# A change to a kernel

A Trainium2 kernel in raw Bass. Each change is traced through the code before it is run; then its result is given, and at the end why.

## The inputs

From the reference program:

~~~python
D_MODEL = 1024
BATCH = 1
SEQ = 512
DEPTH = 1
CHUNK = 64
N_MEM = 256
D_MIX = D_MODEL
D_RNN = D_MIX // 2
D_ATT = D_MIX - D_RNN
N_RNN_BLOCKS = 8
RNN_BLOCK = D_RNN // N_RNN_BLOCKS
CONV_WIDTH = 4
RG_LRU_C = 8.0
N_ATT_HEADS = 8
ATT_HEAD_DIM = D_ATT // N_ATT_HEADS
LEFT_CHUNKS = 8
BAND = (LEFT_CHUNKS + 1) * CHUNK
REL_CLIP = 128
N_XHEADS = 4
XHEAD_DIM = D_MODEL // N_XHEADS
N_GROUPS = 4
EXPERTS_PER_GROUP = 8
N_EXPERTS = N_GROUPS * EXPERTS_PER_GROUP
TOP_K = 2
D_EXPERT = D_MODEL // 2
MOE_BLOCK = 128
D_IN_PROJ = 2 * D_RNN + 3 * D_ATT
EPS = 1e-6
NEG_INF = -1e30
DEPTH_2 = 2
GRID_W = 64
D_MIX_2 = D_MODEL
GROUP_W = D_MIX_2 // 4
HEAD_DIM = 64
CONV_A_WIDTH = 31
GQA_HEADS = GROUP_W // HEAD_DIM
GQA_KV_HEADS = 2
CHUNK_2 = 128
SGU_GROUPS = GROUP_W // HEAD_DIM
SGU_GROUP_DIM = GROUP_W // SGU_GROUPS
MLA_HEADS = GROUP_W // HEAD_DIM
MLA_Q_LORA = 3 * D_MODEL // 16
MLA_KV_LORA = D_MODEL // 8
MLA_NOPE = 64
MLA_ROPE = 32
MLA_V = GROUP_W // MLA_HEADS
Q_BLOCK = 128
def setup_inputs(seed=0):
    out = dict(first_inputs(seed))
    for name, value in second_inputs(seed + 1).items():
        if name != "x":
            out[name + "_2"] = value
    return out
def setup_inputs(seed=0):
    import zlib
    import numpy as np
    out = dict(_drawn_inputs(seed))
    spreads = {}
    factors = {'rnn_ba': 5.763,
     'rnn_bx': 4.884,
     'gn_rnn_w': 2.887,
     'gn_att_w': 2.697,
     'ln2_w': 8.0,
     'mem_norm_w': 5.959,
     'router_group_b': 4.363,
     'router_expert_b': 5.729,
     'final_norm_w': 2.753,
     'conv_a_b_2': 8.0,
     'ln_a_g_2': 8.0,
     'ln_a_b_2': 8.0,
     'qk_norm_q_2': 8.0,
     'qk_norm_k_2': 8.0,
     'sgu_ln_g_2': 8.0,
     'sgu_ln_b_2': 8.0,
     'sgu_b_2': 8.0,
     'mla_q_norm_2': 8.0,
     'mla_kv_norm_2': 8.0,
     'ffn_conv_b_2': 6.622}
    for name, (base, spread) in spreads.items():
        noise = np.random.default_rng([zlib.crc32(name.encode()), seed]).standard_normal(out[name].shape)
        drawn = base * np.exp(spread * noise) if base else spread * noise
        out[name] = jnp.asarray(drawn.astype(out[name].dtype))
    for name, factor in factors.items():
        out[name] = (out[name] * factor).astype(out[name].dtype)
    return out
~~~

## The kernel

This version passes the check below. Parts that the changes do not touch are left out, as marked.

~~~python
from contextlib import ExitStack
import numpy as np
import concourse.bass as bass
from concourse import mybir
F32 = mybir.dt.float32
F32R = mybir.dt.float32r
U32 = mybir.dt.uint32
ALU = mybir.AluOpType
ACT = mybir.ActivationFunctionType
AX = mybir.AxisListType
P = 128
T = 512
TT = T // P
D = 1024
DC = D // P
MEM = 256
HALF = 512
HC = HALF // P
# ... lines 19 to 42 left out
PARTS = ((0, 8), (8, 14), (14, FC))
# ... lines 44 to 50 left out
COLS1 = [("ln1", DC), ("conv_w", CONV * HC), ("conv_b", HC), ("ba", HC), ("bx", HC), ("lam", HC),
         ("gn_rnn", HC), ("gn_att", HC), ("ln2", DC), ("mem", DC), ("ln3", DC), ("final", DC),
         ("lnin_g", DC), ("lnin_b", DC)]
COLS2 = [("ca_w", CONVA * GC), ("ca_b", GC), ("la_g", GC), ("la_b", GC), ("qn", 1), ("kn", 1),
         ("sg_g", GC), ("sg_b", GC), ("mq", 2), ("mkv", 1), ("mix_g", DC), ("mix_b", DC),
         ("fc_w", 3 * 2 * FC), ("fc_b", 2 * FC), ("ffn_g", DC), ("ffn_b", DC)]
C1, N1 = layout(COLS1)
C2, N2 = layout(COLS2)
CONSTS = [("ident", P), ("ones", P), ("lower", P), ("pair", P), ("perm", P), ("perm32", P), ("desc", EPG), ("count", P), ("tok", 2 * TT)]
CK, NK = layout(CONSTS)
A_V, A_XK, A_XV, A_XQ = 16, 24, 32, 40
# ... lines 62 to 67 stand in the diff
    def do(self, ins):
        self.n += 1
        ins.then_inc(self.own, 1)
        self.last = (self.own, self.n)
        return self.last
    def tell(self, ins, sem, base=0):
        self.told[sem.name] = self.told.get(sem.name, 0) + 1
        ins.then_inc(sem, 1)
        self.last = (sem, base + self.told[sem.name])
        return self.last
    def wait(self, step=None):
        sem, n = step or self.last
        self.eng.wait_ge(sem, n)
def build(nc, A, out):
    with ExitStack() as ctx:
        def sb(name, shape, dt=F32):
            return ctx.enter_context(nc.sbuf_tensor(name, shape, dt))
        def sem(name):
            return ctx.enter_context(nc.semaphore(name))
        bank = [ctx.enter_context(nc.psum_tensor(f"bank{i}", [P, T], F32)) for i in range(8)]
        with ExitStack() as places:
# ... lines 89 to 91 left out
            WHL = [place(f"split_weights{i}", [P, 2, 8, 256]) for i in range(2)]
# ... lines 93 to 99 left out
        S = sb("S", [P, FC, T])
        H = sb("H", [P, DC, T])
        MKV = sb("MKV", [P, 8, T])
        QKVG = sb("QKVG", [P, 16, T])
        X = sb("X", [P, DC, T])
# ... lines 105 to 110 left out
        stats = sb("stats", [P, 4, 32])
# ... lines 112 to 122 left out
        KM = MKV[:, 0:4, :].rearrange("p a (b m) -> p (a b) m", m=MEM)
        VM = MKV[:, 4:8, :].rearrange("p (a b) n -> p a (b n)", a=2)
        XR, XC, RG, IG, AD = (S[:, 4 * i:4 * i + 4, :] for i in range(5))
        MT = AUX[:, 0:4, :].rearrange("p a (b m) -> p (a b) m", m=MEM)
        MLO, MHI = (AUXR[:, 4 * i:4 * i + 4, :].rearrange("p a (b m) -> p (a b) m", m=MEM) for i in range(2))
        MSQ = S[:, 16:20, :].rearrange("p a (b m) -> p (a b) m", m=MEM)
        MSUM, MRSTD = S[:, 20, 0:MEM], S[:, 21, 0:MEM]
        LN1, HN = [S[:, c, :] for c in range(DC)], S[:, 8:16, :]
        BIAS = H[:, :, :]
        MIX, MIXL = AUXR[:, 0:8, :], [SP[:, c, :] for c in (16, 17, 18, 19, 4, 5, 6, 7)]
        add_base = {2 * DC: 10, 3 * DC: 16}
        s_const = sem("const_landed")
        s_x = [sem(f"x_or_y_landed{i}") for i in range(4)]
        s_mem = sem("mem_landed")
        s_gates = sem("gate_weights_landed")
        s_biasd = sem("bias_dma")
        s_bias = sem("bias_and_iota_ready")
# ... lines 140 to 152 stand in the diff
        ext = sb("ext", [P, NEXT])
        ext_dram = nc.dram_tensor("ext_scratch", (HEADS, NEXT), F32).ap()
        ext_copies = nc.dram_tensor("ext_copies", (P, HEADS, NEXT), F32).ap()
        att_cfg = []
        def halves(j, t):
            return [(2 * j + i, slice(64 * i, 64 * i + 64), slice(t * P, (t + 1) * P)) for i in range(2)]
        pairs = []
        for j in range(HEADS // 2):
            for t in range(TT):
                keys = (t + 1) * P
                pairs.append(dict(
                    j=j, t=t, keys=keys,
                    scores=[(Q[r, j, tt], K[r, j, 0:keys]) for h, r, tt in halves(j, t)],
                    bias=[H[:, h, T - keys:T] for h, r, tt in halves(j, t)],
                    values=[(r, lambda kt, h=h: V[:, kt, h * 64:(h + 1) * 64]) for h, r, tt in halves(j, t)]))
        att_cfg.append(dict(pairs=pairs, depth=1, sems=att, dest=lambda c: S[:, 12 + c, :]))
        units = []
        QX = QKVG[:, 0:8, :]
        for h in range(XHEADS):
            for t in range(TT):
                units.append(dict(
                    scores=[(QX[:, 2 * h + c, t * P:(t + 1) * P], KM[:, 2 * h + c, :]) for c in range(2)],
                    keys=MEM, t=t, bias=None, pt=h % 2,
                    values=[(5 + c, slice(0, P), lambda kt, f=(2 * h + c) * P: VM[:, kt, f:f + P]) for c in range(2)],
                    out=[(2 * h, 5), (2 * h + 1, 6)] if t == TT - 1 else []))
        att_cfg.append(dict(units=units, sems=att, base=(HEADS * TT, HEADS // 2), dest=lambda c: XH[:, c, :], scale=float(D // XHEADS) ** -0.5))
        SS = S[:, 0:4, :]
# ... lines 180 to 200 left out
        def rt(*dims):
# ... lines 202 to 204 left out
            half, at = divmod(rt_at[0], T)
# ... lines 206 to 240 left out
        def as_f32(a):
            return a.bitcast(F32)
# ... lines 243 to 269 left out
        def moe_sync(sp):
            sp.wait_ge(wl_done, UA)
# ... lines 272 to 295 left out
        def moe_gpsimd(pool, st):
# ... lines 297 to 302 left out
            def gather(i, index):
                pool.indirect_dma_start(XB[i], None, rows_dram, bass.IndirectOffsetOnAxis(index, 0), bounds_check=T - 1, oob_is_err=False).then_inc(xb_landed[i], 16)
# ... lines 305 to 317 left out
        def moe_tensor(pe):
# ... lines 319 to 361 left out
            def down(i, s, first, to=2):
                for k in range(HC):
                    for h in range(2):
                        half = h if first else 1 - h
# ... lines 366 to 454 left out
        def moe_vector(dve, st):
# ... lines 456 to 493 left out
            step(dve.tensor_tensor(flat_tok, flat_hots, const("tok", 2 * TT)[:, :, None].to_broadcast([P, 2 * TT, EXPERTS]), ALU.mult))
            dve.wait_ge(routed, 2)
            before = bank[6][:, 0:TT * EXPERTS].rearrange("p (t n) -> p t n", n=EXPERTS)
# ... lines 497 to 550 left out
                step(dve.tensor_tensor(tok_more, hot_more, const("tok", 2 * TT)[:, :, None].to_broadcast([P, 2 * TT, 16]), ALU.mult))
# ... lines 552 to 555 left out
            def build(i, tok):
                return dve.tensor_scalar(SPREAD[i], IOTA, tok, None, ALU.is_equal).then_inc(c_built, 1)
            def y_low(p, of=2):
                r, other = slice(SLOT * p, SLOT * p + SLOT), slice(SLOT * (1 - p), SLOT * (1 - p) + SLOT)
                dve.tensor_tensor(YL[r, 0:512], bank[of][r, :], as_f32(YH[r, 0:512]), ALU.subtract)
                return dve.tensor_tensor(YL[r, 512:1024], bank[of][other, :], as_f32(YH[r, 512:1024]), ALU.subtract).then_inc(ys_laid, 1)
# ... lines 562 to 647 left out
        def moe_scalar(act, st):
# ... lines 649 to 663 left out
            def lay_x(i):
                act.activation(XBT[i], bank[4][:, :].rearrange("p (c s) -> p c s", s=SLOT), ACT.Copy).then_inc(x_laid, 1)
            def gate():
                act.activation(SG, bank[6][SLOT:P, :], ACT.Silu).then_inc(sg_done, 1)
            def lay_product(i):
                act.activation(AT[i], bank[5][:, 0:256].rearrange("p (c s) -> p c s", s=SLOT), ACT.Copy).then_inc(a_laid, 1)
            def lay_y(p, of=2):
                r, other = slice(SLOT * p, SLOT * p + SLOT), slice(SLOT * (1 - p), SLOT * (1 - p) + SLOT)
                act.activation(YH[r, 0:512], bank[of][r, :], ACT.Copy)
                act.activation(YH[r, 512:1024], bank[of][other, :], ACT.Copy).then_inc(ys_laid, 1)
# ... lines 674 to 680 left out
            for b in range(EXPERTS):
# ... lines 682 to 685 left out
                if b == EXPERTS - 1:
                    for g in range(UA, UA + 2):
                        act.dma_start(raw_half(g).rearrange("p k n -> p (k n)"), unit_source(g)).then_inc(half_landed[g % 2], 16)
# ... lines 689 to 742 left out
        SUM = sum_sq
# ... lines 744 to 758 left out
        g_sq, g_stat, g_rstd, g_n, g_turned, g_rot = (sem(f"gqa_{n}") for n in ("squared", "stat", "rstd", "normed", "turned", "rotated"))
        m_sq, m_stat, m_rstd, m_n, m_turned, m_rot = (sem(f"mla_{n}") for n in ("squared", "stat", "rstd", "normed", "turned", "rotated"))
        mix_done, oc_done, oa_done, mix_high, mix_low = sem("sgu_mixed"), sem("o_c_done"), sem("o_a_done"), sem("mix_high"), sem("mix_low")
        r_done, r_free = sem("layer_res_done"), sem("layer_res_added")
        half_landed = [sem(f"half_slot_landed{i}") for i in range(2)]
        wh_done, wl_done, xh_done = sem("weights_high"), sem("weights_low"), sem("x_high")
        xl_done, ph_done, pl_done = sem("x_low"), sem("product_high"), sem("product_low")
        f_done, f_free, f_silu, f_act = sem("up_tiles"), sem("up_tiles_convolved"), sem("silu_ready"), sem("ffn_product")
        latt = {k: sem(f"{k}_layer") for k in ("scored", "shifted", "expd", "normed", "turned", "laid", "summed", "att_out", "att_low")}
# ... lines 768 to 785 left out
        for p, (lo, hi) in enumerate(PARTS):
# ... lines 787 to 801 left out
        a_used += [(sem_, base + 2 * u + 2) for sem_, base in ((res_done, 0), (tile_done, A_XQ), (res_done, DC)) for u in range(4)]
        assert len(a_used) == UA
        def unit_used(g):
            l, kind, a, b = units[g]
            if kind == "stage":
                return a_used[g]
            if kind == "in":
                return t_done, tile_no(l, IN_UNITS[a][-1]) + 1
            if kind == "out":
                return r_done, l * NR_DONE + 2 * a + 2
            n = g - UA - l * NU - NF
            if kind == "up":
                return f_done, l * 2 * FC + 2 * ups.index(n) + 2
            return r_done, l * NR_DONE + DC + 2 * downs.index(n) + 2
# ... lines 816 to 821 left out
        def unit_source(g):
# ... lines 823 to 831 left out
            lo, hi = PARTS[a]
            return A["ffn_w_down"][l, :, 4 * lo * 256 + b * (hi - lo) * 256:4 * lo * 256 + (b + 1) * (hi - lo) * 256]
        def raw_half(g):
            return ring[0][:, 4 * (g % 2):4 * (g % 2) + 4, :].rearrange("p a (b n) -> p (a b) n", n=256)[:, 0:k_chunks(g), :]
# ... lines 836 to 852 left out
        l_cfg = dict(pairs=l_pairs, depth=2, sems=latt, dest=lambda c: XH[:, att_chunk[c], :], low=True)
        def layer_sync(sp):
# ... lines 855 to 858 left out
            for l in range(L2):
# ... lines 860 to 867 left out
                for g in range(4):
                    src = A["sgu_b"][l, g:g + 1, :]
                    sp.dma_start(sgb[64 * (g % 2):64 * (g % 2) + 64, g // 2, :], src.to_broadcast([64, P])).then_inc(s_small, 16)
                for g in range(UA + l * NU, UA + (l + 1) * NU):
                    if g >= UA + 2:
                        sp.wait_ge(wl_done, g - 1)
                        sp.dma_start(raw_half(g).rearrange("p k n -> p (k n)"), unit_source(g)).then_inc(half_landed[g % 2], 16)
            for c in range(0, DC, 2):
                sp.wait_ge(ln_ready, (2 * L2 - 1) * DC + c + 2)
                sp.dma_start(out.rearrange("(k p) t -> p k t", p=P)[:, c:c + 2, :], X[:, c:c + 2, :]).then_inc(s_out, 16)
            sp.wait_ge(s_out, 16 * DC // 2)
        def layer_gpsimd(pool, st):
            for l in range(L2):
# ... lines 881 to 892 left out
                for kv in range(2):
                    half = 1 - kv
                    pool.dma_start(K2[64 * half:64 * half + 64, kv, :], KG[64 * kv:64 * kv + 64, :]).then_inc(keys_landed, 16)
# ... lines 896 to 904 left out
        def layer_tensor(pe):
            pe.wait_ge(s_tab, 16)
            for l in range(L2):
# ... lines 908 to 921 left out
                def in_unit(a):
                    g = UA + l * NU + a
                    pe.wait_ge(wl_done, g + 1)
# ... lines 925 to 975 left out
                for half, name in enumerate(("vf0", "vf1")):
                    acc = free_tile(name)
                    for t in range(2):
                        tok = slice((2 * half + t) * P, (2 * half + t + 1) * P)
# ... lines 980 to 1029 left out
                for m in range(N_OUT):
                    g = UA + l * NU + N_IN + m
                    pe.wait_ge(wl_done, g + 1)
# ... lines 1033 to 1054 left out
                def layernorm(use, a, b, last_add):
# ... lines 1056 to 1059 left out
                    pe.matmul(acc[:, :], ones, X[:, DC - 1, :], start=False, stop=True).then_inc(ln_stat, 1)
# ... lines 1061 to 1066 left out
                for n, (kind, a, b) in enumerate(ffn):
                    g = UA + l * NU + NF + n
                    ks = k_chunks(g)
                    pe.wait_ge(wl_done, g + 1)
# ... lines 1071 to 1103 left out
        def unit_low(dve, st, g):
            ks, nc_ = k_chunks(g), unit_cols(g)
            w = WHL[g % 2]
            dve.wait_ge(wh_done, g + 1)
            st.tell(dve.tensor_tensor(w[:, 1, 0:ks, 0:nc_], raw_half(g)[:, :, 0:nc_], as_f32(w[:, 0, 0:ks, 0:nc_]), ALU.subtract), wl_done)
        def unit_high(act, st, g):
            ks, nc_ = k_chunks(g), unit_cols(g)
            act.wait_ge(half_landed[g % 2], 16 * (g // 2 + 1))
            if g >= 2:
                act.wait_ge(*unit_used(g - 2))
            st.tell(act.activation(WHL[g % 2][:, 0, 0:ks, 0:nc_], raw_half(g)[:, :, 0:nc_], ACT.Copy), wh_done)
# ... lines 1115 to 1120 left out
        def layer_vector(dve, st):
# ... lines 1122 to 1139 left out
            def normed(use, a, b, g, low=None, bias=None):
# ... lines 1141 to 1158 left out
            for l in range(L2):
# ... lines 1160 to 1169 left out
                def conv(a, b):
                    for n in range(a, b):
                        i = order[n]
                        for c in range(GC):
                            o = i - CONVA // 2
                            w = col2(l, "ca_w", i * GC + c)
                            lo, hi = max(0, -o), T - max(0, o)
# ... lines 1177 to 1272 left out
                def convolve(j, m):
# ... lines 1274 to 1276 left out
                    src, dst = bank[n % 4], QKVG[:, b, :]
# ... lines 1278 to 1313 left out
        def layer_scalar(act, st):
# ... lines 1315 to 1319 left out
            def normed(use, a, b, unit, split=True):
# ... lines 1321 to 1323 left out
                st.do(act.activation(rstd[:, :], rstd[:, :], ACT.Ln, bias=eps[:, 1:2])); st.wait()
                st.tell(act.activation(rstd[:, :], rstd[:, :], ACT.Exp, scale=-0.5), ln_rstd)
                def bias(c):
# ... lines 1327 to 1344 left out
            for l in range(L2):
                g0 = UA + l * NU
                act.wait_ge(s_small, 16 * 9 * (l + 1))
                def evac(name, *parts, func=ACT.Copy):
                    act.wait_ge(t_done, tile_no(l, name) + 1)
                    for i, (dst, rows) in enumerate(parts):
                        ins = act.activation(dst, tile_bank(l, name)[rows, :], func)
                        st.tell(ins, t_free) if i == len(parts) - 1 else st.do(ins)
# ... lines 1353 to 1378 left out
                def roots(stat, done, before, rs, scales, banks):
                    for i, (r, s, b) in enumerate(zip(rs, scales, banks)):
                        act.wait_ge(stat, before + i + 1)
# ... lines 1382 to 1390 left out
                def small_mean2(sems, a, r):
                    act.wait_ge(sems["stat"], 2 * l + 1)
                    st.tell(act.activation(r, bank[a][:, :], ACT.Square, scale=1.0 / GW), sems["mean2"])
                def small_root(sems, r, k=None):
# ... lines 1395 to 1400 left out
                    st.tell(act.activation(r, r, ACT.Exp, scale=-0.5), sems["rstd"])
# ... lines 1402 to 1479 left out
        def _(sp):
            for i in range(4):
                sp.dma_start(X[:, 2 * i:2 * i + 2, :].rearrange("p a t -> p (a t)"), A["xT"][:, 2 * T * i:2 * T * (i + 1)]).then_inc(s_x[i], 16)
            sp.dma_start(konst[:, :], A["konst"]).then_inc(s_const, 16)
            sp.dma_start(cols[:, :], A["cols"]).then_inc(s_const, 16)
            for g in range(UA):
                if g >= 2:
                    sp.wait_ge(wl_done, g - 1)
                sp.dma_start(raw_half(g).rearrange("p k n -> p (k n)"), unit_source(g)).then_inc(half_landed[g % 2], 16)
# ... lines 1489 to 1493 left out
                if g == 28:
                    sp.wait_ge(att["scored"], 48)
                    load_expert(sp, EWD[0], "expert_down_w", 0, d_landed[0])
                    sp.wait_ge(att["summed"], 48)
# ... lines 1498 to 1503 left out
        def _(pool):
# ... lines 1505 to 1508 left out
            for g, w in enumerate(("rnn_wa", "rnn_wx")):
                for half in range(2):
                    pool.dma_start(gatew[64 * half:64 * half + 64, g, :, 64 * half:64 * half + 64],
                                   A[w].rearrange("(c h) i o -> h i c o", h=2)[half]).then_inc(s_gates, 16)
# ... lines 1513 to 1519 left out
            pool.wait_ge(tile_done, 4)
            pool.dma_start(ext_copies, bass.AP(ext_dram.tensor, 0, [[0, P], [NEXT, HEADS], [1, NEXT]])).then_inc(s_biasd, 16)
            pool.wait_ge(s_biasd, 48)
            pool.wait_ge(tile_done, A_XK)
# ... lines 1524 to 1528 left out
        def pe_pairs(pe, cfg, l, first=None, fill=None):
            s, pairs = cfg["sems"], cfg["pairs"]
            before, outs = 2 * len(pairs) * l, len(pairs) // TT * l
            for step in range(len(pairs) + 2):
                p = step
                if p < len(pairs):
                    x = pairs[p]
                    if first:
                        first("scores", p)
                    for i, (q, k) in enumerate(x["scores"]):
                        if p >= cfg["depth"]:
                            pe.wait_ge(s["shifted"], before + 2 * (p - cfg["depth"]) + i + 1)
                        pe.matmul(bank[2 * (p % cfg["depth"]) + i][:, 0:x["keys"]], q, k, start=True, stop=True).then_inc(s["scored"], 1)
                p = step - 2
                if 0 <= p:
                    x = pairs[p]
                    t = slice(x["t"] * P, (x["t"] + 1) * P)
                    if first:
                        first("values", p)
                    pe.wait_ge(s["laid"], before + 2 * p + 2)
                    if x["t"] == 0 and x["j"] >= 2:
                        pe.wait_ge(s["att_out"], outs + x["j"] - 1)
                        if "low" in cfg:
                            pe.wait_ge(s["att_low"], outs + x["j"] - 1)
                    last = x["keys"] // P - 1
                    for kt in range(last + 1):
                        for i, (r, v) in enumerate(x["values"]):
                            mm = pe.matmul(bank[7 - x["j"] % 2][r, t], v(kt), PT[:, i, kt, t], start=(kt == 0), stop=(kt == last))
                            if kt == last:
                                mm.then_inc(s["summed"], 1)
                if fill:
                    fill(step)
                p = step - 1
                if 0 <= p < len(pairs):
                    x = pairs[p]
                    if first:
                        first("turn", p)
                    for i in range(2):
                        u = 2 * p + i
                        pe.wait_ge(s["normed"], before + u + 1)
                        if p:
                            pe.wait_ge(s["laid"], before + u - 1)
                        for kt in range(x["keys"] // P):
                            mm = pe.transpose(bank[4 + i][:, kt * P:(kt + 1) * P], SS[:, u % 4, kt * P:(kt + 1) * P], ident)
                        mm.then_inc(s["turned"], 1)
        def dve_pairs(dve, st, cfg, l, inside=None, low=None):
            s = cfg["sems"]
            before, outs = 2 * len(cfg["pairs"]) * l, len(cfg["pairs"]) // TT * l
            def out_low(j):
                dve.wait_ge(s["att_out"], outs + j + 1)
                dst, high = low(j)
                st.tell(dve.tensor_tensor(dst, bank[7 - j % 2][:, :], high, ALU.subtract), s["att_low"])
            for p, x in enumerate(cfg["pairs"]):
                n = x["keys"]
                for i in range(2):
                    u = 2 * p + i
                    dve.wait_ge(s["scored"], before + u + 1)
                    if p >= 2:
# ... lines 1587 to 1595 stand in the diff
                for i in range(2):
                    u = 2 * p + i
                    dve.wait_ge(s["expd"], before + u + 1)
                    st.do(dve.reciprocal(stats[:, 2, u:u + 1], stats[:, 1, u:u + 1]))
                    st.wait()
                    st.tell(dve.tensor_scalar(SS[:, u % 4, 0:n], SS[:, u % 4, 0:n], stats[:, 2, u:u + 1], None, ALU.mult), s["normed"])
                if inside:
                    inside(p)
                if low and p >= TT + 2 and (p - 2) % TT == 0:
                    out_low((p - 2) // TT - 1)
            if low:
                out_low(len(cfg["pairs"]) // TT - 1)
        def act_pairs(act, st, cfg, l, inside=None):
            s, pairs = cfg["sems"], cfg["pairs"]
            before = 2 * len(pairs) * l
            for step in range(len(pairs) + 2):
                p = step
                if p < len(pairs):
# ... lines 1614 to 1622 stand in the diff
                    n = x["keys"]
                    for i in range(2):
                        u = 2 * p + i
                        act.wait_ge(s["turned"], before + u + 1)
                        if p >= TT:
                            act.wait_ge(s["summed"], before + u - 2 * TT + 1)
                        st.tell(act.activation(PT[:, i, 0:n // P, x["t"] * P:(x["t"] + 1) * P],
                                               bank[4 + i][:, 0:n].rearrange("p (k t) -> p k t", t=P), ACT.Copy), s["laid"])
                p = step - 2
                if 0 <= p and pairs[p]["t"] == TT - 1:
                    act.wait_ge(s["summed"], before + 2 * p + 2)
                    j = pairs[p]["j"]
                    st.tell(act.activation(cfg["dest"](j), bank[7 - j % 2][:, :], ACT.Copy), s["att_out"])
                if inside and step < len(pairs):
# ... lines 1637 to 1642 left out
        def pe_attention(pe, cfg, fill):
            s, units = cfg["sems"], cfg["units"]
            before, outs = cfg["base"]
            for step in range(len(units) + 3):
                fill(step)
                u = step
                if u < len(units):
                    x = units[u]
                    if u >= 3:
                        pe.wait_ge(s["shifted"], before + u - 2)
                    for i, (q, k) in enumerate(x["scores"]):
                        mm = pe.matmul(bank[u % 3][:, 0:x["keys"]], q, k, start=(i == 0), stop=(i == len(x["scores"]) - 1))
                    mm.then_inc(s["scored"], 1)
                u = step - 2
                if 0 <= u < len(units):
                    x = units[u]
                    pe.wait_ge(s["normed"], before + u + 1)
                    if u >= 2:
                        pe.wait_ge(s["laid"], before + u - 1)
                    for kt in range(x["keys"] // P):
                        mm = pe.transpose(bank[3 + u % 2][:, kt * P:(kt + 1) * P], SS[:, u % 3, kt * P:(kt + 1) * P], ident)
                    mm.then_inc(s["turned"], 1)
                for u in cross_values(step):
                    x = units[u]
                    t = slice(x["t"] * P, (x["t"] + 1) * P)
                    pe.wait_ge(s["laid"], before + u + 1)
# ... lines 1669 to 1674 left out
                    mm.then_inc(s["summed"], 1)
        def dve_attention(dve, st, cfg, fill):
            s, units = cfg["sems"], cfg["units"]
            before, outs = cfg["base"]
            def out_low(h):
                for c, b in units[TT * h + TT - 1]["out"]:
                    dve.wait_ge(s["att_out"], outs + c + 1)
                    st.tell(dve.tensor_tensor(SP[:, 12 + c, :], bank[b][:, :], as_f32(XH[:, c, :]), ALU.subtract), cross_low)
            for step in range(len(units) + 1):
                fill(step)
                u = step
                if u < len(units):
                    x = units[u]
                    n = x["keys"]
                    dve.wait_ge(s["scored"], before + u + 1)
                    if u >= 3:
                        dve.wait_ge(s["turned"], before + u - 2)
                    if x["bias"]:
                        aux, h = x["bias"]
                        st.tell(dve.tensor_tensor(SS[:, u % 3, 0:n], bank[u % 3][:, 0:n], aux[:, h, T - n:T], ALU.add), s["shifted"])
                        st.wait()
                        st.tell(dve.tensor_reduce(stats[:, 0, u:u + 1], SS[:, u % 3, 0:n], AX.X, ALU.max, negate=True), s["shifted_max"])
                    else:
                        st.tell(dve.tensor_scalar(SS[:, u % 3, 0:n], bank[u % 3][:, 0:n], RS2_SCORE[:, x["t"]:x["t"] + 1], None, ALU.mult, ALU.min,
                                                  accum_out=stats[:, 0, u:u + 1]), s["shifted"])
                u = step - 1
                if 0 <= u:
                    n = units[u]["keys"]
                    dve.wait_ge(s["expd"], before + u + 1)
                    st.do(dve.reciprocal(stats[:, 2, u:u + 1], stats[:, 1, u:u + 1]))
                    st.wait()
                    st.tell(dve.tensor_scalar(SS[:, u % 3, 0:n], SS[:, u % 3, 0:n], stats[:, 2, u:u + 1], None, ALU.mult), s["normed"])
# ... lines 1707 to 1709 left out
        def act_attention(act, st, cfg, fill):
            s, units = cfg["sems"], cfg["units"]
            before, outs = cfg["base"]
            for step in range(len(units) + 3):
                fill(step)
                u = step
                if u < len(units):
                    x = units[u]
                    n = x["keys"]
                    act.wait_ge(s["shifted_max"] if x["bias"] else s["shifted"], before + u + 1)
                    st.tell(act.activation(SS[:, u % 3, 0:n], SS[:, u % 3, 0:n], ACT.Exp, bias=stats[:, 0, u:u + 1],
                                           scale=1.0 if x["bias"] else -1.0, accum_out=stats[:, 1, u:u + 1]), s["expd"])
                u = step - 2
                if 0 <= u < len(units):
                    x = units[u]
                    n = x["keys"]
                    act.wait_ge(s["turned"], before + u + 1)
                    if u >= 2 * TT:
                        act.wait_ge(s["summed"], before + u - 2 * TT + 1)
# ... lines 1729 to 1731 left out
                if 0 <= u and units[u]["out"]:
                    act.wait_ge(s["summed"], before + u + 1)
# ... lines 1734 to 1736 left out
        def _(pe):
            def split_unit(g, n0, done, free, count, n=T, before=None, order=tuple(range(DC)), together=False):
                pe.wait_ge(wl_done, g + 1)
# ... lines 1740 to 1745 left out
                hi, lo = count
# ... lines 1747 to 1761 left out
            def token_unit(g, n0, tt, hi, lo):
                pe.wait_ge(wl_done, g + 1)
                w = WHL[g % 2]
                for t in range(tt):
                    if n0 + t >= 4:
                        pe.wait_ge(tile_free, n0 + t - 3)
                    tok = slice(t * P, (t + 1) * P)
                    for k in range(DC):
                        for q, (u, x) in enumerate(((0, hi(k)), (0, lo(k)), (1, hi(k)))):
                            mm = pe.matmul(bank[(n0 + t) % 4][:, 0:256], x[:, tok], w[:, u, k, :], start=(k == 0 and q == 0), stop=(k == DC - 1 and q == 2))
                    mm.then_inc(tile_done, 1)
            pe.wait_ge(s_const, 32)
            def rms(name, parts, acc=bank[7]):
                for i, (sem_, n, x) in enumerate(parts):
                    pe.wait_ge(sem_, n)
                    mm = pe.matmul(acc[:, :], ones, x, start=(i == 0), stop=(i == len(parts) - 1))
                mm.then_inc(a_stat, 1)
            rms("ln1", ((a_add, 5, LN1[0]), (a_sq, 7, LN1[6]), (a_sq, 8, LN1[7])))
            xin = (lambda k: XH[:, k, :], lambda k: XL[:, k, :])
            tiles = lambda n: dict(n0=n, done=tile_done, free=tile_free)
            split_unit(0, **tiles(0), count=xin, before=lambda k: pe.wait_ge(a_lo, k + 1), together=True)
# ... lines 1783 to 1785 left out
            pe.matmul(bank[4][:, 0:MEM], ones, MSUM, start=True, stop=True).then_inc(mem_stat, 1)
# ... lines 1787 to 1794 left out
            pe.wait_ge(s_gates, 64)
            gates(0)
            split_unit(3, **tiles(6), count=xin)
            gates(1)
            gates(2)
            split_unit(4, **tiles(8), count=xin)
            gates(3)
            for g in range(5, 8):
                split_unit(g, **tiles(2 * g), count=xin)
            token_unit(8, A_V, TT, *xin)
# ... lines 1805 to 1828 stand in the diff
            mixed = (lambda k: MIX[:, k, :], lambda k: MIXL[k])
            split_unit(18, **res(0), count=mixed, before=lambda k: pe.wait_ge(a_lo, DC + k + 1), together=True)
            for u in range(1, 4):
                split_unit(18 + u, **res(2 * u), count=mixed)
            xq = (lambda k: XH[:, k, :], lambda k: SP[:, 8 + k, :])
            def token_squares(parts):
                for sem_, n, x in parts:
                    pe.wait_ge(sem_, n)
                for t in range(TT):
                    for i, (sem_, n, x) in enumerate(parts):
# ... lines 1839 to 1841 left out
            split_unit(22, **tiles(A_XQ), count=xq, before=lambda k: pe.wait_ge(a_lo, 2 * DC + k + 1), together=True)
            token_squares(((a_add, 16, SUM), (a_sq, 24, square[1])))
            for u in range(1, 3):
                split_unit(22 + u, **tiles(A_XQ + 2 * u), count=xq)
            pe.wait_ge(tile_free, A_XQ + 6)
            def last_queries(step):
                if step == 2:
                    split_unit(25, **tiles(A_XQ + 6), count=xq)
                    pe.wait_ge(tile_free, A_XQ + DC)
            pe_attention(pe, att_cfg[1], last_queries)
            xo = (lambda k: XH[:, k, :], lambda k: SP[:, 12 + k, :])
            split_unit(26, **res(8), count=xo, before=lambda k: pe.wait_ge(cross_low, k + 1), together=True)
# ... lines 1854 to 1863 left out
            token_squares(((a_add, 22, SUM), (a_sq, 32, square[1])))
# ... lines 1865 to 1868 left out
        def _(dve):
# ... lines 1870 to 1888 left out
            def normed_split(stat, before, chunks, src, w, dst, lo, order=None):
                def low(c):
                    dve.wait_ge(a_hi, before + c + 1)
# ... lines 1892 to 1902 left out
            def conv(c):
                dve.wait_ge(tile_free, c + 1)
# ... lines 1905 to 1925 left out
            st.do(dve.tensor_tensor(sm(5), sm(1), sm(5), ALU.subtract)); st.wait()
# ... lines 1927 to 1932 left out
            unit_low(dve, st, 4)
# ... lines 1934 to 1936 left out
            unit_low(dve, st, 5)
            for c in range(HC):
# ... lines 1939 to 1941 left out
            st.tell(dve.tensor_tensor(MLO, MT, as_f32(MHI), ALU.subtract), side_dve)
            unit_low(dve, st, 6)
            for c in range(HC):
# ... lines 1945 to 1947 left out
                if c == 1:
                    unit_low(dve, st, 7)
            unit_low(dve, st, 8)
# ... lines 1951 to 1957 left out
            unit_low(dve, st, 9)
            scan(2)
            scan(3)
            unit_low(dve, st, 10)
            unit_low(dve, st, 11)
            def add_squares(base, m, n):
                dve.wait_ge(a_sq, base + m + 1)
                if m > 1:
                    st.wait()
                st.tell(dve.tensor_tensor(SUM, square[0] if m == 1 else SUM, square[m % 2], ALU.add), a_add)
            dve.wait_ge(s_biasd, 32)
            for m in range(1, HC):
                add_squares(DC, m, HC)
            unit_low(dve, st, 12)
            unit_low(dve, st, 13)
# ... lines 1973 to 1984 stand in the diff
                    add_squares(DC + HC, 2, HC)
            dve_pairs(dve, st, att_cfg[0], 0, inside)
            unit_low(dve, st, 19)
            for c in range(HC):
                dve.wait_ge(a_hi, DC + c + 1)
                st.tell(dve.tensor_tensor(MIXL[c], G[:, c, :], as_f32(MIX[:, c, :]), ALU.subtract), a_lo)
            normed_split(2, DC + HC, HC, lambda c: S[:, 12 + c, :], lambda c: col("gn_att", c), lambda c: S[:, 12 + c, :],
                         lambda c: (MIXL[4 + c], as_f32(MIX[:, 4 + c, :])))
            def x_low(c):
                dve.wait_ge(a_hi, 2 * DC + c + 1)
                st.tell(dve.scalar_tensor_tensor(SP[:, 8 + c, :], X[:, c, :], col("ln2", c), as_f32(XH[:, c, :]), ALU.mult, ALU.subtract), a_lo)
            def residual(first, base, g, split=False):
                for m in range(DC):
                    dve.wait_ge(res_done, first + m + 1)
                    st.tell(dve.tensor_tensor(X[:, m, :], X[:, m, :], bank[(first + m) % 4][:, :], ALU.add), res_free)
                    if split and m:
                        x_low(m - 1)
                    if m % 2 and m < 6 and g + m // 2 < UA:
                        unit_low(dve, st, g + m // 2)
                    if 1 <= m < DC - 1:
                        dve.wait_ge(a_sq, base + m + 1)
                        if m > 1:
                            dve.wait_ge(a_add, add_base[base] + m - 1)
                        st.tell(dve.tensor_tensor(SUM, square[0] if m == 1 else SUM, square[m % 2], ALU.add), a_add)
            residual(0, 2 * DC, 20, split=True)
            x_low(DC - 1)
            for g in range(23, 26):
                unit_low(dve, st, g)
                if g == 24:
                    dve.wait_ge(a_rstd, 4)
                    st.tell(dve.tensor_scalar(RS2_SCORE, RS2, -att_cfg[1]["scale"], None, ALU.mult), side_dve)
                    st.wait()
            def last_queries(step):
                if step == 3:
                    unit_low(dve, st, 26)
                    unit_low(dve, st, 27)
            dve_attention(dve, st, att_cfg[1], last_queries)
# ... lines 2022 to 2024 left out
        def _(act):
# ... lines 2026 to 2033 left out
            def root(stat, chunks, acc=bank[7], r=rstd[:, :], n=T, counted=a_stat, done=a_rstd):
                act.wait_ge(counted, stat + 1)
                st.do(act.activation(r, acc[:, 0:n], ACT.Ln, scale=1.0 / (chunks * P), bias=eps[:, 0:1])); st.wait()
                st.tell(act.activation(r, r, ACT.Exp, scale=-0.5), done)
# ... lines 2038 to 2044 left out
            def evac(dst, src, func=ACT.Copy, scale=1.0, b=None):
                act.wait_ge(tile_done, n[0] + 1)
                st.tell(act.activation(dst, src(bank[n[0] % 4 if b is None else b]), func, scale=scale), tile_free)
                n[0] += 1
            full = lambda b: b[:, :]
            half = lambda b: b[:, 0:256]
# ... lines 2051 to 2062 left out
            st.tell(act.activation(sm(1), sm(0), ACT.Exp, scale=-1.0), side_act); st.wait()
# ... lines 2064 to 2072 left out
            for c in range(2):
                evac(G[:, c, :], full, ACT.Gelu_apprx_tanh)
            for c in range(2):
                gate(c)
            unit_high(act, st, 5)
            for c in range(2, 4):
                evac(G[:, c, :], full, ACT.Gelu_apprx_tanh)
            for c in range(2, 4):
                gate(c)
            unit_high(act, st, 6)
            act.wait_ge(side_dve, 2 + DC)
            st.tell(act.activation(MHI, MT, ACT.Copy), side_act)
            for c in range(2):
                evac(Q[:, c, :], full, scale=HD ** -0.5)
            act.wait_ge(side_dve, 2)
            for c in range(HC):
                st.tell(act.activation(AD[:, c, :], RG[:, c, :], ACT.Exp, scale=small[:, 32 + c:33 + c]), ia_done)
                st.tell(act.activation(RG[:, c, :], RG[:, c, :], ACT.Tanh, scale=small[:, 28 + c:29 + c]), ia_done)
            unit_high(act, st, 7)
            for c in range(2, 4):
                evac(Q[:, c, :], full, scale=HD ** -0.5)
            unit_high(act, st, 8)
            for c in range(HC):
                act.wait_ge(y_rnn, c + 1)
                st.tell(act.activation(RG[:, c, :], RG[:, c, :], ACT.Sqrt, bias=eps[:, 2:3]), nh_done)
            log_exp(act)
            for c in range(2):
                evac(K[:, c, :], full)
            unit_high(act, st, 9)
            for c in range(2, 4):
                evac(K[:, c, :], full)
            for u in range(2):
                for t in range(TT):
                    if t == TT - 1:
                        unit_high(act, st, 10 + u)
                    evac(V[:, t, u * 256:u * 256 + 256], half)
            for c in range(HC):
                act.wait_ge(y_rnn, HC + c + 1)
# ... lines 2111 to 2128 stand in the diff
                    if c == 2:
                        act.wait_ge(a_add, 9)
                    st.tell(act.activation(square[c % 2], S[:, 12 + c, :], ACT.Square), a_sq)
            act_pairs(act, st, att_cfg[0], 0, inside)
            act.wait_ge(a_add, 9)
            st.wait()
            st.tell(act.activation(square[1], S[:, 15, :], ACT.Square), a_sq)
            for c in range(HC):
                high(DC + c + 1, MIX[:, c, :], G[:, c, :])
            root(2, HC)
            for c in range(HC):
                high(DC + HC + c + 1, MIX[:, 4 + c, :], S[:, 12 + c, :])
            def squares(first, base, m):
                if m >= 2:
                    act.wait_ge(a_add, add_base[base] + max(1, m - 2))
                act.wait_ge(res_free, first + m + 1)
                st.tell(act.activation(square[m % 2], X[:, m, :], ACT.Square), a_sq)
            for m in range(DC):
                if m % 2 == 0 and m:
                    unit_high(act, st, 19 + m // 2)
                act.wait_ge(res_free, m + 1)
                st.tell(act.activation(XH[:, m, :], X[:, m, :], ACT.Identity, scale=col("ln2", m)), a_hi)
                squares(0, 2 * DC, m)
            for u in range(3):
                unit_high(act, st, 23 + u)
                for c in range(2 * u, 2 * u + 2):
                    evac(QX[:, c, :], full)
                if u == 0:
                    root(3, DC, bank[7], RS2, TT)
            def last_queries(step):
                if step == 2:
                    unit_high(act, st, 26)
                    for c in range(6, 8):
                        evac(QX[:, c, :], full)
                    unit_high(act, st, 27)
            act_attention(act, st, att_cfg[1], last_queries)
            for m in range(DC):
                if m % 2 == 0 and 0 < m < 6:
                    unit_high(act, st, 27 + m // 2)
# ... lines 2168 to 2175 left out
def layouts(i):
# ... lines 2177 to 2213 left out
    half = [d for d in range(P)]
# ... lines 2215 to 2236 left out
        cut = []
# ... lines 2238 to 2243 left out
        return rows(np.concatenate(cut, axis=1))
# ... lines 2245 to 2264 left out
def kernel(**inputs):
# ... lines 2266 to 2271 left out
    for name, a in layouts(inputs).items():
        a = _np.ascontiguousarray(a)
        arrays[f"in_{name}"] = a
        A[name] = nc.dram_tensor(f"in_{name}", a.shape, _mybir.dt.from_np(a.dtype), kind="ExternalInput").ap()
# ... lines 2276 to 2279 left out
~~~

## The check

Each version is built for the chip and then run in the instruction-level simulator with its race detector on. The run must end, and the outputs must be finite and agree with the reference within bounds. A version can fail by a data race, a semaphore race, a deadlock, NaN or inf, wrong values, a read of memory that it has not written, or a refusal by the build. The simulator fills memory that was never written with NaN and refuses most reads of bytes that still belong to an earlier tile. The race detector takes semaphore waits and drains, with what follows from them, as order. Queue order serves between TensorE's matmuls and transposes, except in the row-tile case below; on another engine it does not order a compute instruction's write after an earlier compute instruction's read, whatever the distance. It also counts as data races, when nothing orders them, two engines on one PSUM bank and 32-partition quadrant, reads included; two matmuls from different row tiles of one tiling mode into one bank and quadrant; and two Pool instructions in which different Q7 cores both read or both write the same 16 partitions, the cores being counted from each operand's start partition. A wait on an engine's compute instruction covers its earlier compute instructions. Most reads of SBUF or PSUM bytes last written under another tensor's name are refused, padding included.

## Change 1, to the kernel above

~~~diff
--- before.py
+++ after.py
@@ -62,6 +62,7 @@
 A_UNITS = (("w_in", 10), ("xk_w", 4), ("xv_w", 4), ("w_out", 4), ("xq_w", 4), ("xo_w", 4))
 UA = sum(n for _, n in A_UNITS)
 GATE_BANKS = ((5, 6), (4, 7))
+MEM_STEPS = (0, 1, 3, 4, 5, 7, 8, 9, 11, 12, 13, 15)
 class Steps:
     def __init__(self, eng, own):
         self.eng, self.own, self.n, self.last, self.told = eng, own, 0, None, {}
@@ -140,13 +141,14 @@
         act_own, dve_own, pool_own = sem("act_steps"), sem("dve_steps"), sem("pool_steps")
         tile_done, tile_free = sem("tile_done"), sem("tile_free")
         a_sq, a_add, a_stat, a_rstd = sem("x_squares"), sem("x_squares_added"), sem("x_stat"), sem("x_rstd")
+        mem_high = sem("memory_weights_first_half_high")
         a_hn, a_hi, a_lo = sem("x_normed"), sem("x_normed_high"), sem("x_normed_low")
         side_act, side_dve, mem_stat = sem("mem_and_lambda_act"), sem("mem_and_lambda_dve"), sem("mem_stat")
         cross_low, in_ready = sem("cross_low"), sem("ln_in_ready")
         xc_done, gate_done, gate_free = sem("conv_done"), sem("gates_done"), sem("gates_free")
         y_rnn = sem("y_rnn")
         rg_done, ia_done, nh_done = sem("r_i_done"), sem("decay_done"), sem("root_done")
-        att = {k: sem(k) for k in ("scored", "shifted", "shifted_max", "expd", "normed", "turned", "laid", "summed", "att_out")}
+        att = {k: sem(k) for k in ("scored", "shifted", "expd", "normed", "turned", "laid", "summed", "att_out")}
         res_done, res_free = sem("res_done"), sem("res_free")
         gatew = sb("gatew", [P, 2, HC, P])
         NEXT = P + T - 1
@@ -1587,9 +1589,8 @@
                         dve.wait_ge(s["turned"], before + u - 3)
                     src = bank[2 * (p % cfg["depth"]) + i][:, 0:n]
                     if x["bias"]:
-                        st.tell(dve.tensor_tensor(SS[:, u % 4, 0:n], src, x["bias"][i], ALU.add), s["shifted"])
-                        st.wait()
-                        st.tell(dve.tensor_reduce(stats[:, 0, u:u + 1], SS[:, u % 4, 0:n], AX.X, ALU.max, negate=True), s["shifted_max"])
+                        st.tell(dve.tensor_tensor_reduce(SS[:, u % 4, 0:n], src, x["bias"][i], -1.0, 3e38, ALU.add, ALU.min,
+                                                         stats[:, 0, u:u + 1]), s["shifted"])
                     else:
                         st.tell(dve.tensor_scalar(SS[:, u % 4, 0:n], src, -x["scale"], None, ALU.mult, ALU.min,
                                                   accum_out=stats[:, 0, u:u + 1]), s["shifted"])
@@ -1614,9 +1615,9 @@
                     n = pairs[p]["keys"]
                     for i in range(2):
                         u = 2 * p + i
-                        act.wait_ge(s["shifted_max"] if pairs[p]["bias"] else s["shifted"], before + u + 1)
+                        act.wait_ge(s["shifted"], before + u + 1)
                         st.tell(act.activation(SS[:, u % 4, 0:n], SS[:, u % 4, 0:n], ACT.Exp, bias=stats[:, 0, u:u + 1],
-                                               scale=1.0 if pairs[p]["bias"] else -1.0, accum_out=stats[:, 1, u:u + 1]), s["expd"])
+                                               scale=-1.0, accum_out=stats[:, 1, u:u + 1]), s["expd"])
                 p = step - 1
                 if 0 <= p < len(pairs):
                     x = pairs[p]
@@ -1805,24 +1806,29 @@
             token_unit(9, A_V + TT, TT, *xin)
             mem_in = (lambda k: MHI[:, k, :], lambda k: MLO[:, k, :])
             pe.wait_ge(side_dve, 11)
-            for u in range(4):
+            for u in range(2):
                 split_unit(10 + u, **tiles(A_XK + 2 * u), count=mem_in, n=MEM)
-                if u == 1:
-                    rms("gn_rnn", ((a_add, 8, SUM),))
-            pe.wait_ge(tile_free, A_XV - 2)
-            def memory_values(p):
-                if p % 2 and p < 2 * DC:
-                    n = p // 2
-                    g = 14 + n // 2
+            rms("gn_rnn", ((a_add, 8, SUM),))
+            pe.wait_ge(tile_free, A_XK + 2)
+            def memory_tiles(p):
+                if p in MEM_STEPS:
+                    n = MEM_STEPS.index(p)
+                    g = 12 + n // 2
                     pe.wait_ge(wl_done, g + 1)
-                    pe.wait_ge(tile_free, A_XV + n - 1)
+                    pe.wait_ge(tile_free, A_XK + 4 + n - 1)
                     tok = slice((n % 2) * P, (n % 2 + 1) * P)
                     hi, lo = mem_in
+                    if n < 4:
+                        for k in range(DC):
+                            for q, (u, x) in enumerate(((0, hi(k)), (0, lo(k)), (1, hi(k)))):
+                                mm = pe.matmul(bank[2 + n % 2][:, 0:MEM], WHL[g % 2][:, u, k, tok], x, start=(k == 0 and q == 0), stop=(k == DC - 1 and q == 2))
+                        mm.then_inc(tile_done, 1)
+                        return
                     for k in range(DC):
                         for q, (u, x) in enumerate(((0, hi(k)), (0, lo(k)), (1, hi(k)))):
                             mm = pe.matmul(bank[2 + n % 2][:, 0:256], x[:, tok], WHL[g % 2][:, u, k, :], start=(k == 0 and q == 0), stop=(k == DC - 1 and q == 2))
                     mm.then_inc(tile_done, 1)
-            pe_pairs(pe, att_cfg[0], 0, fill=memory_values)
+            pe_pairs(pe, att_cfg[0], 0, fill=memory_tiles)
             pe.wait_ge(tile_free, A_XQ)
             rms("gn_att", ((a_add, 10, SUM), (a_sq, 16, square[1])))
             res = lambda n: dict(n0=n, done=res_done, free=res_free)
@@ -1973,12 +1979,22 @@
             dve.wait_ge(a_rstd, 2)
             for c in range(HC):
                 st.tell(dve.scalar_tensor_tensor(G[:, c, :], G[:, c, :], col("gn_rnn", c), rstd[:, :], ALU.mult, ALU.mult), a_hn)
-            unit_low(dve, st, 14)
-            unit_low(dve, st, 15)
             dve.wait_ge(s_bias, 1)
             def inside(p):
-                if p in (4, 8, 12):
-                    unit_low(dve, st, 15 + p // 4)
+                if p - 2 in MEM_STEPS[1::2]:
+                    g = 14 + MEM_STEPS.index(p - 2) // 2
+                    w = WHL[g % 2]
+                    dve.wait_ge(wh_done, g + 1)
+                    st.wait()
+                    st.tell(dve.tensor_tensor(w[:, 1, DC // 2:DC, 0:256], raw_half(g)[:, DC // 2:DC, 0:256],
+                                              as_f32(w[:, 0, DC // 2:DC, 0:256]), ALU.subtract), wl_done)
+                if p - 1 in MEM_STEPS[1::2]:
+                    j = MEM_STEPS.index(p - 1) // 2
+                    g = 14 + j
+                    w = WHL[g % 2]
+                    dve.wait_ge(mem_high, j + 1)
+                    st.do(dve.tensor_tensor(w[:, 1, 0:DC // 2, 0:256], raw_half(g)[:, 0:DC // 2, 0:256],
+                                            as_f32(w[:, 0, 0:DC // 2, 0:256]), ALU.subtract))
                 if p == 10:
                     add_squares(DC + HC, 1, HC)
                 if p == 14:
@@ -2111,18 +2127,25 @@
                 if c >= 2:
                     act.wait_ge(a_add, 5 + c - 1)
                 st.tell(act.activation(square[c % 2], G[:, c, :], ACT.Square), a_sq)
-            for u in range(4):
+            for u in range(2):
                 unit_high(act, st, 12 + u)
                 for c in range(2 * u, 2 * u + 2):
                     evac(KM[:, c, :], half)
-                if u == 1:
-                    root(1, HC)
+            root(1, HC)
             def inside(p):
-                if p % 2:
-                    m = p // 2
-                    evac(VM[:, m % 2, (m // 2) * 256:(m // 2 + 1) * 256], half, b=2 + m % 2)
-                    if m % 2:
-                        unit_high(act, st, 16 + m // 2)
+                if p in MEM_STEPS:
+                    n = MEM_STEPS.index(p)
+                    m = n - 4
+                    evac(KM[:, 4 + n, :] if n < 4 else VM[:, m % 2, (m // 2) * 256:(m // 2 + 1) * 256], half, b=2 + n % 2)
+                    if n % 2:
+                        g = 14 + n // 2
+                        act.wait_ge(half_landed[g % 2], 16 * (g // 2 + 1))
+                        act.wait_ge(*unit_used(g - 2))
+                        st.tell(act.activation(WHL[g % 2][:, 0, 0:DC // 2, 0:256], raw_half(g)[:, 0:DC // 2, 0:256], ACT.Copy), mem_high)
+                if p - 1 in MEM_STEPS[1::2]:
+                    g = 14 + MEM_STEPS.index(p - 1) // 2
+                    st.wait()
+                    st.tell(act.activation(WHL[g % 2][:, 0, DC // 2:DC, 0:256], raw_half(g)[:, DC // 2:DC, 0:256], ACT.Copy), wh_done)
                 if p in (5, 9, 13):
                     c = (p - 5) // 4
                     act.wait_ge(att["att_out"], c + 1)
~~~

### Trace

1. Hunks in order.
   - `MEM_STEPS` is added: 12 step numbers, with `[1::2]` = (1, 4, 7, 9, 12, 15).
   - Semaphore `mem_high` is added, and `shifted_max` leaves `att`.
   - DVE: the bias branch becomes one `tensor_tensor_reduce` into `SS[u % 4]` and `stats[:, 0, u]`.
   - ACT: the Exp waits only on `shifted`, with scale -1.0.
   - PE: key units 12 and 13 (tiles 28..31) move into the pair loop beside value units 14..17 (tiles 32..39), on banks 2 and 3. The wait before the pairs becomes `tile_free >= 26`.
   - DVE `inside`: the low parts of units 14 onward are made in halves.
   - ACT `inside`: evacuations follow `MEM_STEPS`. The high parts are made in halves, the first counted on `mem_high` and the second on `wh_done`.

2. Softmax. `tensor_tensor_reduce(..., -1.0, 3e38, ALU.add, ALU.min, stats)` takes a scale and a start value. Read that way, SS = -(score+bias) and the statistic is min(-(s)) = -max. Exp with scale -1 and bias -max gives exp(s - max). A mask of -1e30 becomes 1e30, below 3e38. Only one input is in PSUM, which VectorE permits. The Trainium skill does not state this builder's argument order, but the reading agrees with the neighbouring `tensor_scalar` form. One completion on `shifted` covers both the row and the statistic.

3. Is the removed name still used? `dve_attention` and `act_attention` index `s["shifted_max"]` only when `x["bias"]` is truthy, and their units have `bias=None`. The conditional expression does not evaluate the missing key. `latt` never held that key, so the layer pairs took the non-bias path already, and their scale stays -1.0.

4. Banks. Tiles 24..27 use banks 0..3. Scores at depth 1 use banks 0 and 1, so tiles 24 and 25 must be evacuated: `tile_free >= 26` says so. Tile n waits for `A_XK + 4 + n - 1` = 27+n. At n=0 bank 2 needs tile 26 freed, count 27. At n=1 bank 3 needs tile 27 freed, count 28. At n=2 bank 2 needs tile 28 freed, count 29. At n=11 the count 38 means tile 37 is freed, again bank 3. Transposes use 4 and 5, values 7 and 6. `root(1, HC)` reads bank 7 on ACT before any `laid`, and the first values wait for `laid` 2. No bank meets two engines.

5. Shapes. For n<4, `WHL[g % 2][:, u, k, tok]` is [128,128] and `x` is `MHI[:, k, :]`, [128,256]. The output is features by memory, 256 columns, evacuated to `KM[:, 4 + n, :]`. Unit 12 gives chunks 4 and 5, unit 13 gives 6 and 7. For n=4, m=0 and `VM[:, 0, 0:256]` is written, matching unit 14. n=11 has m=7: `VM[:, 1, 768:1024]`, unit 17.

6. First trips of the split weights. ACT makes highs 12 and 13 before the pairs, so `wh_done` = 14. The unchanged DVE calls make lows 12 and 13, so `wl_done` = 14. PE fill(0) and fill(1) use unit 12. ACT inside(1) evacuates tile 29, waits for `unit_used(12)`, writes chunks 0..3 of unit 14 and raises `mem_high` to 1. ACT inside(2) does `st.wait()`, writes chunks 4..7, and `wh_done` = 15. DVE inside(2) waits `mem_high >= 1`; inside(3) waits `wh_done >= 15`, and its own `st.wait()` covers the first half before `wl_done` = 15. PE needs unit 14 at step 5.

7. Could SP overwrite the raw slot early? Raw 16 waits for `wl_done >= 15`, raised by the DVE second half after its wait. That half waited on `wh_done`, whose producer waited for ACT's first half. Both raw readers are therefore covered.

8. Middle trips. Unit 15: ACT 4 and 5, DVE 5 and 6, PE at 8. Unit 16: ACT 7 and 8, DVE 8 and 9, PE at 11. Unit 17: ACT 9 and 10, DVE 10 and 11, PE at 13. Each is made before PE asks for it.

9. Last trips. For index 9, step 12, unit 18 gets its first half at ACT inside(12) and its second at inside(13). DVE handles it at 13 and 14. Now `wh_done` = 19 and `wl_done` = 19. For index 11, step 15, ACT inside(15) evacuates tile 39 and writes the first half of unit 19, `mem_high` = 6. The second half needs `p - 1 == 15`, so p = 16. Does inside(16) exist?

10. There are 4 x 4 = 16 pairs. `act_pairs` loops 18 steps but guards with `if inside and step < len(pairs):`, so the last step is 15. The call line itself is left out. An offset call that skipped p=0 would lose tile 28's evacuation, so it would not rescue the code. Under the printed guard p = 16 never arrives.

11. Is unit 19's high part finished elsewhere? The removed code called `unit_high(act, st, 16 + m // 2)` with m=7, which was unit 19. After `act_pairs` the printed code has the square, `high(...)`, `root(2, HC)`, `high(...)`, and then `unit_high(act, st, 19 + m // 2)` starting at m=2, unit 20. Nothing printed raises `wh_done` to 20 before unit 20.

12. Who needs it? DVE, right after `dve_pairs`, runs `unit_low(dve, st, 19)`, whose first act is `dve.wait_ge(wh_done, 20)`. The count stands at 19. The later DVE work is behind this wait: the `MIXL` lows, `normed_split` and `residual`. ACT can raise `wh_done` next only at unit 20, after `act.wait_ge(res_free, 1)` for m=0. `res_free` comes from `residual` on DVE, behind the stalled wait. PE's `split_unit(18, ...)` also waits for `a_lo` counts from that DVE code. The cycle is closed on every schedule.

13. Other places. DVE never runs its p = 16 or 17 branches, which is consistent with keeping the whole `unit_low(19)` afterwards. SP waits for `wl_done` = 20 before raw 21 and stalls too. `rms("gn_rnn")` waits for `a_add` 8 before the pairs; those sums precede the unit 12 low on DVE and depend on nothing moved.

14. Weighing. Bank reuse, the weight slots and the softmax rewrite close on printed waits. The certain fault is the missing second half of unit 19: `wh_done` stops at 19 while DVE waits for 20, and the only later increment depends on DVE. The forecast is a hang just after the first attention. The residual doubt is the left-out body under the guard in `act_pairs`.

Verdict before the run: it deadlocks (chance of passing: 4 in 100).

### Result

The version deadlocked.

~~~text
DeadlockException: Deadlock detected!
simulate(): machine quiescent with 62 timeline(s) still parked — deadlock:
  core 0 I-100: parked on SemWait { wait: SyncWait { sync_type: semaphore, id: 210, ant_name: Some("weights_low"), wait_mode: sem_ge_imm, wait_value: Some(20), wait_reg: None }, receive_overhead_ns: 0 }
  core 0 I-11474: parked on SemWait { wait: SyncWait { sync_type: semaphore, id: 209, ant_name: Some("weights_high"), wait_mode: sem_ge_imm, wait_value: Some(20), wait_reg: None }, receive_overhead_ns: 7 }
  core 0 I-15103: parked on SemWait { wait: SyncWait { sync_type: semaphore, id: 119, ant_name: Some("x_normed"), wait_mode: sem_ge_imm, wait_value: Some(13), wait_reg: None }, receive_overhead_ns: 8 }
[cut]
~~~

## Trying a fix

Steps 9 to 12 found this fault: DVE is parked in `unit_low(dve, st, 19)` on `weights_high` 20, SP before raw 21 on `weights_low` 20, and ACT, earlier than step 12 put it, on `x_normed` 13. ACT must finish unit 19 straight after `act_pairs`. The message is cut.

~~~diff
--- before.py
+++ after.py
@@ -2154,4 +2154,6 @@
                     st.tell(act.activation(square[c % 2], S[:, 12 + c, :], ACT.Square), a_sq)
             act_pairs(act, st, att_cfg[0], 0, inside)
+            st.wait()
+            st.tell(act.activation(WHL[1][:, 0, DC // 2:DC, 0:256], raw_half(19)[:, DC // 2:DC, 0:256], ACT.Copy), wh_done)
             act.wait_ge(a_add, 9)
             st.wait()
~~~

The added copy raises `wh_done` to 20 before ACT waits for anything behind DVE's `unit_low(dve, st, 19)`. That call makes both low halves, so `wl_done` reaches 20. The slot is safe: ACT waited for unit 17 and the landing at step 15, and raw 21 waits for `wl_done` 20. No count repeats. The rewritten softmax has not yet been checked for values, so wrong values or a race behind the hang remain the doubt. Chance of passing: 87 in 100.

The patched version passed the check.

The pass confirms that unit 19's missing half was the fault, and the tensor_tensor_reduce rewrite passes with it; the version was not run on a chip. The patch cures the fault and keeps the change. Its added `st.wait()` was not tested alone. Reading `x_normed` 13 as ACT's wait rests on left-out lines, the body of `high` among them, so "likely" was due there.

## Why change 1 failed

The code decides the case: a wait whose only later increments lie behind it is never met, so a chip would hang too (not run). Before the change, `unit_high(act, st, 16 + m // 2)` made all of unit 19 in one call at p = 15, since m = 7, and its `wh_done` increment needed no later step.

The trace in hindsight. Steps 9 to 12 decided it. The recount agrees: units 14 to 18 complete on ACT at steps 2, 5, 8, 10 and 13, and the next `unit_high` printed after the pairs is for unit 20. Step 12 passes over an earlier stop: ACT likely parks in `high(DC + HC + c + 1, ...)`, ahead of its `res_free` wait; the cycle is the same.

Step 10 left a doubt about unseen lines under the guard, and the message settles it. Step 2 read the argument order of `tensor_tensor_reduce` by analogy; the patched version passed with those lines unchanged, which supports the reading in the simulator.

To carry over. When one operation in a step callback is split so that its second half and its semaphore increment fall in the next step, check that a next step exists after the last scheduled one, by comparing the last entry with the loop guard, or that code after the loop makes the rest, as the patch does here; then count the increments against the first wait that needs them.
